# A change to a kernel

A Trainium2 kernel in raw Bass. Each change is traced through the code before it is run; then its result is given, and at the end why.

## The inputs

From the reference program:

~~~python
D_MODEL = 1024
BATCH = 1
SEQ = 256
DEPTH = 2
GRID_W = 64
CTX_LEN = 256
NORM_EPS = 1e-6
ROPE_THETA = 10000.0
Q_BLOCK = 128
GDN_HEADS = 8
GDN_DK = 64
GDN_DV = 64
GDN_CONV = 5
GDN_CHUNK = 64
GDN_QK_W = GDN_HEADS * GDN_DK
GDN_V_W = GDN_HEADS * GDN_DV
MLA_HEADS = 8
MLA_NOPE = 64
MLA_ROPE = 32
MLA_V = 64
MLA_Q_LORA = 256
MLA_KV_LORA = 128
NA_HEADS = 8
NA_DIM = 64
NA_WIN_H = 8
NA_WIN_W = 16
NA_W = NA_HEADS * NA_DIM
GQA_HEADS = 8
GQA_KV_HEADS = 2
GQA_DIM = 64
D_FF = -(-(8 * D_MODEL) // (3 * 256)) * 256
EVEN_SPLITS = (2 * GDN_QK_W + GDN_V_W, GDN_V_W, 2 * GDN_HEADS, 2 * GDN_HEADS, MLA_Q_LORA, MLA_KV_LORA, MLA_ROPE)
ODD_SPLITS = (NA_W, NA_W, NA_W, GQA_HEADS * GQA_DIM, GQA_KV_HEADS * GQA_DIM, GQA_KV_HEADS * GQA_DIM)
IN_EVEN = sum(EVEN_SPLITS)
IN_ODD = sum(ODD_SPLITS)
MIX_EVEN = GDN_V_W + MLA_HEADS * MLA_V
MIX_ODD = NA_W + GQA_HEADS * GQA_DIM
N_EVEN = (DEPTH + 1) // 2
N_ODD = DEPTH // 2
HEAD_DIM = 64
ATTN_WIDTH = D_MODEL // 2
KV_HEADS = 2
def setup_inputs(seed=0):
    out = dict(first_inputs(seed))
    for name, value in second_inputs(seed + 1).items():
        if name != "x":
            out[name + "_2"] = value
    return out
def setup_inputs(seed=0):
    import zlib
    import numpy as np
    out = dict(_drawn_inputs(seed))
    spreads = {}
    factors = {'mla_q_norm': 4.703,
     'mla_kv_norm': 2.98,
     'na_rpb': 12.351,
     'gqa_q_norm': 4.458,
     'gqa_k_norm': 4.477,
     'conv_ln_b_2': 4.665,
     'gdn_out_norm': 2.921}
    for name, (base, spread) in spreads.items():
        noise = np.random.default_rng([zlib.crc32(name.encode()), seed]).standard_normal(out[name].shape)
        drawn = base * np.exp(spread * noise) if base else spread * noise
        out[name] = jnp.asarray(drawn.astype(out[name].dtype))
    for name, factor in factors.items():
        out[name] = (out[name] * factor).astype(out[name].dtype)
    return out
~~~

## The kernel

This version passes the check below. Parts that the changes do not touch are left out, as marked.

~~~python
from contextlib import ExitStack
from dataclasses import dataclass
import concourse.bass as bass
from concourse import mybir
import numpy as np
F32 = mybir.dt.float32
I32 = mybir.dt.int32
ALU = mybir.AluOpType
ACT = mybir.ActivationFunctionType
AX = mybir.AxisListType.X
P = 128
D = 1024
KT = D // P
S = 256
T2 = 2 * S
GRID = 64
FF = 2816
# ... lines 18 to 23 left out
CB = 16
# ... lines 25 to 28 left out
def columns(width, start=0):
    return [list(range(start + P * i, start + P * (i + 1))) for i in range(width // P)]
EVEN_ODD = [0, 2, 4, 6, 1, 3, 5, 7]
# ... lines 32 to 37 left out
def pack_tiles(w, tiles, rows=None):
    rows = np.arange(w.shape[0]) if rows is None else rows
    out = []
    for t in tiles:
        t = np.array(t)
        b = np.zeros((len(rows), P), np.float32)
        b[:, t >= 0] = w[rows][:, t[t >= 0]]
        out.append(b.reshape(-1, P, P))
    return np.concatenate(out)
def pack_rows(w, tiles):
    b = pack_tiles(w, tiles)
    n = len(tiles)
    return np.ascontiguousarray(b.reshape(n, -1, P, P).transpose(1, 0, 2, 3)).reshape(-1, P, P)
def interleaved(a, b, k):
    return np.concatenate([a.reshape(-1, 1, k, P, P), b.reshape(-1, 1, k, P, P)], 1).reshape(-1, P, P)
def in_quarters(a, b, k):
# ... lines 54 to 59 stand in the diff
    out.append(mods[0])
    out.append(pack_tiles(x["w_in_even"][0], even_in_columns()))
    out += mods[1:5]
    kv = x["mla_w_kv_up"][0]
    out.append(pack_tiles(x["mla_w_q_up"][0], [list(range(96 * h, 96 * h + 96)) + [-1] * 32 for h in range(HEADS)]))
    out.append(pack_tiles(kv, [[128 * h + i for h in (2 * j, 2 * j + 1) for i in range(64)] for j in range(4)]))
# ... lines 66 to 69 left out
    for i in range(2):
        if i == 1:
            w = x["w_in_odd"][0]
            out.append(pack_tiles(w, paired(1536)))
            out.append(pack_tiles(w, columns(128, 2048)))
            out.append(pack_tiles(w, columns(512)))
            out.append(pack_tiles(w, columns(512, 512)))
            out.append(pack_rows(w, columns(512, 1024)))
            out.append(pack_rows(w, columns(128, 2176)))
# ... lines 79 to 85 stand in the diff
        out.append(pack_tiles(w, columns(512, o[6])))
        out.append(pack_tiles(w, columns(256, o[7])))
        out.append(pack_rows(w, [list(range(o[5], o[5] + 16)) + [-1] * 112]))
        out.append(pack_tiles(w, [list(range(o[4], o[4] + 64)) * 2]))
        out.append(pack_tiles(w, columns(1024, o[3])))
        out.append(pack_tiles(w, paired(0)))
# ... lines 92 to 98 left out
        rows = np.concatenate([np.array(t) for t in paired(0)] + [np.arange(512, 1024)])
# ... lines 100 to 120 left out
def constant_parts():
# ... lines 122 to 132 left out
    for d in range(2):
        for lv in range(6):
            b = 1 << lv
            lo, hi = (s, t) if d == 0 else (t, s)
# ... lines 137 to 170 left out
    at, out = 0, {}
# ... lines 172 to 199 left out
class Counter:
    def __init__(self, sem):
        self.sem, self.n = sem, 0
    def reserve(self, k):
        b = self.n
        self.n += k
        return b
# ... lines 207 to 210 left out
class Plan:
# ... lines 212 to 221 left out
        self.psum = ctx.enter_context(nc.psum_tensor("banks", [P, 8, 512], F32))
# ... lines 223 to 229 left out
    def counter(self, name):
        if name not in self.counters:
            self.counters[name] = Counter(self.ctx.enter_context(self.nc.semaphore(name)))
        return self.counters[name]
    def c(self, name):
        at, n = self.const_at[name]
        return self.const[:, at:at + n]
    def v(self, name):
        at, n = self.vector_at[name]
# ... lines 239 to 249 left out
    def arrived(self, pe, i):
        c = i // CB
        if c > self.seen_chunk:
            pe.wait_ge(self.chunk_arrived[c % RING].sem, 16 * (c // RING + 1))
            self.seen_chunk = c
    def add(self, **programs):
        self.programs.append(programs)
    def in_turn(self, eng, name):
        sig = self.steps[name]
        def step(ins):
            sig.n += 1
            ins.then_inc(sig.sem, 1)
            eng.wait_ge(sig.sem, sig.n)
            return ins
        return step
def matmul_stage(K, n_m, n_k, rhs, T, evac, deps, who=None, k_ready=None, rows=None, banks=(0, 1, 2, 3), squares=False):
# ... lines 266 to 268 left out
    after = []
# ... lines 270 to 274 left out
    added = K.counter("squares_added")
# ... lines 276 to 310 left out
    K.add(tensor=tensor, scalar=taker("scalar"), vector=sum_squares if squares else taker("vector"))
# ... lines 312 to 317 left out
def token_stage(K, n_k, width, lhs, n_t, evac, deps, banks=(0, 1, 2, 3)):
# ... lines 319 to 322 left out
    def tensor(pe):
        need(pe, deps)
        for k in range(n_k):
            K.arrived(pe, first + k * n)
            for t in range(n_t):
                mm = pe.matmul(K.bank(banks[t], width), lhs(k, t), K.block(first + k * n, n)[:, 0:width], start=(k == 0), stop=(k == n_k - 1))
        mm.then_inc(made.sem, 1)
    def scalar(act):
        act.wait_ge(made.sem, b + 1)
        for t in range(n_t):
            evac(act, t, K.bank(banks[t], width)).then_inc(out.sem, 1)
    K.add(tensor=tensor, scalar=scalar)
    return [(out, e + n_t)]
def scale_stage(K, groups, T, lhs, scale, apply, deps, eps="eps", n_apply=None, src_ready=None, sums=None):
    squared, summed, rooted, applied = (K.counter(n) for n in ("squared", "summed", "rooted", "applied"))
    n = 1 if sums is not None else sum(len(g) for g in groups)
    sq, su, ro = squared.reserve(n if sums is None else 0), summed.reserve(n), rooted.reserve(len(groups))
# ... lines 340 to 368 left out
    def vector(dve):
        step = K.in_turn(dve, "vector")
        for g in range(len(groups)):
            dve.wait_ge(rooted.sem, ro + g + 1)
            r = K.inverse[:, g % 2, 0:T]
            step(dve.reciprocal(r, K.root[:, g % 2, 0:T]))
            apply(dve, g, r, lambda ins: ins.then_inc(applied.sem, 1))
    K.add(scalar=scalar, tensor=tensor, vector=vector)
    return applied, ap, [(applied, ap + (n_apply or len(groups)))]
def modulated_norm(K, h, T, lo, gain, shift, out, deps, src_ready=None):
# ... lines 379 to 387 left out
    applied, ap, ready = scale_stage(K, [[h[:, k, lo:lo + T] for k in range(KT)]], T, K.c("ones"), 1.0 / D, apply, deps, n_apply=KT, src_ready=src_ready)
    if shift is None:
        return (lambda k: [(applied, ap + k + 1)]), ready
    def scalar(act):
        for k in range(KT):
            act.wait_ge(applied.sem, ap + k + 1)
            for hf in halves:
                o = hf * S - lo
                ins = act.activation(out[:, k, o:o + S], out[:, k, o:o + S], ACT.Identity, bias=shift(k, hf))
            ins.then_inc(shifted.sem, 1)
    K.add(scalar=scalar)
# ... lines 399 to 413 left out
    applied, ap, ready = scale_stage(K, [[y[:, k, 0:T] for k in range(KT)]], T, K.c("ones"), 1.0 / D, apply, deps, n_apply=KT, sums=K.sums[:, 0:T])
    return ready, lambda k: [(applied, ap + k + 1)]
class Modulation:
    def __init__(self, K, layer, n, silu, mod, product_bank, turned_bank, row=None):
        self.K, self.layer, self.n, self.silu, self.mod = K, layer, n, silu, mod
        self.banks = product_bank, turned_bank
        self.sig = [K.counter(x) for x in ("mod_product", "mod_kept", "mod_turned", "mod_added")]
        self.at = [x.reserve(1 if i else KT) for i, x in enumerate(self.sig)]
        self.first = [K.next_blocks(16, (self.sig[0], self.at[0] + k + 1)) for k in range(KT)]
        self.row = K.root[:, self.at[1] % 2, :] if row is None else row
    def after(self, i):
        return [(self.sig[i], self.at[i] + (1 if i else KT))]
    def product(self, pe, lo=0, hi=KT):
        if lo == 0:
            need(pe, self.K.silu_ready)
        for k in range(lo, hi):
            for j in range(4):
                self.K.arrived(pe, self.first[k] + 4 * j)
                o = self.K.psum[32 * j:32 * j + 32, self.banks[0], :]
                mm = pe.matmul(o, self.silu[:, k, :], self.K.block(self.first[k] + 4 * j, 4), start=(k == 0), stop=(k == KT - 1))
            mm.then_inc(self.sig[0].sem, 1)
# ... lines 435 to 444 left out
    def add(self, dve):
        need(dve, self.after(2))
        bias = self.K.v("b_mod").rearrange("p (l n j m) -> p l n j m", l=2, n=3, j=4)[:, self.layer, self.n]
        two = self.K.bank(self.banks[1]).rearrange("p (m j c x) -> p j m c x", m=4, j=4, c=2)[:, :, :, :, 0]
        out = self.mod[:, self.layer, 16 * self.n:16 * self.n + 16, :].rearrange("p (j m) c -> p j m c", j=4)
        dve.tensor_tensor(out=out, in0=two, in1=bc(bias, 3, 2), op=ALU.add).then_inc(self.sig[3].sem, 1)
def first_norm(K, h, piece, gains, gain, shift, out, tokens_ready, rest_of_constants):
    counts = {"n_square": KT, "n_sum": 1, "n_root": 1, "n_inverse": 1, "n_unit": KT, "n_gains": 1, "n_by_scalar": KT // 2, "n_by_vector": KT // 2}
    sg = {n: K.counter(n) for n in counts}
    at = {n: sg[n].reserve(c) for n, c in counts.items()}
    r = K.inverse[:, 0, :]
    halves = lambda k: [(out[:, k, hf * S:hf * S + S], gain(k, hf), shift(k, hf)) for hf in range(2)]
    def tensor(pe):
        piece.product(pe, 0, 4)
        for k in range(KT):
            pe.wait_ge(sg["n_square"].sem, at["n_square"] + k + 1)
            mm = pe.matmul(K.bank(5), K.c("ones"), out[:, k, :], start=(k == 0), stop=(k == KT - 1))
        mm.then_inc(sg["n_sum"].sem, 1)
        piece.product(pe, 4, KT)
        piece.turn(pe)
# ... lines 465 to 469 left out
        act.activation(r, K.bank(5), ACT.Sqrt, bias=K.c("eps"), scale=1.0 / D).then_inc(sg["n_root"].sem, 1)
# ... lines 471 to 493 left out
    K.add(tensor=tensor, scalar=scalar, vector=vector)
# ... lines 495 to 498 left out
    def vector(dve):
        need(dve, deps)
        todo(dve, K.in_turn(dve, "vector")).then_inc(sig.sem, 1)
    K.add(vector=vector)
# ... lines 503 to 511 left out
def attention_stage(K, rounds, outs, deps, buf, beside=None):
# ... lines 513 to 515 left out
    sg = {x: K.counter(x) for x in names}
    at = {x: sg[x].reserve(c) for x, c in names.items()}
    by = [i % 4 == 3 for i in range(n)]
    kept = [K.counter("turned_out_by_scalar"), K.counter("turned_out_by_vector")]
    kept_at = [kept[v].reserve(1) + 1 for v in by]
    prob, probT, small, spread = buf
    maximum, total, inverse = small[:, 0:4], small[:, 4:8], small[:, 8:12]
    def hit_kept(eng, i):
        eng.wait_ge(kept[by[i]].sem, kept_at[i])
    def take(eng, i):
# ... lines 526 to 530 left out
        o, ps = probT[:, i % 4, 0:nk, :], K.bank(4 + j, rounds[r].n).rearrange("p (k n) -> p k n", k=nk)
        ins = eng.tensor_copy(o, ps) if by[i] else eng.activation(o, ps, ACT.Copy)
        ins.then_inc(kept[by[i]].sem, 1)
    def tensor(pe):
        need(pe, deps)
        def score(r):
            x = rounds[r]
            ps = [K.bank((2 * r + j) % 4, x.n) for j in range(2)]
# ... lines 539 to 549 left out
        def turn(r):
# ... lines 551 to 605 left out
    def vector(dve):
        for r in range(len(rounds) + 2):
# ... lines 608 to 613 left out
            if r < len(rounds):
# ... lines 615 to 618 left out
                dve.reciprocal(inverse[:, s:s + 2], total[:, s:s + 2]).then_inc(sg["row_inverses"].sem, 1)
                if beside:
                    beside(dve, r)
            if r >= 5 and (r - 2) % 4 == 3:
# ... lines 623 to 626 left out
                ps, iv = (a.rearrange("p (a n) -> p a n", a=o.shape[1]) for a in (K.bank(6), spread))
                dve.tensor_tensor(out=o, in0=ps, in1=iv, op=ALU.mult).then_inc(sg["group_out"].sem, 1)
    K.add(tensor=tensor, scalar=scalar, vector=vector)
    return [(sg["group_out"], at["group_out"] + len(outs))]
def rope_stage(K, items, rot, T, deps, tmp):
    turned, done = K.counter("rotated"), K.counter("roped")
    n = len(items)
    b, e = turned.reserve(n), done.reserve(n)
    def tensor(pe):
        need(pe, deps)
        for i, (x, lo, hi, *_) in enumerate(items):
            if i >= 2:
                pe.wait_ge(done.sem, e + i - 1)
            pe.matmul(K.psum[lo:hi, 4 + i % 2, 0:T], rot[lo:hi, lo:hi], x, start=True, stop=True).then_inc(turned.sem, 1)
    def vector(dve):
        step = K.in_turn(dve, "vector")
        need(dve, deps)
        for i, (x, lo, hi, cos, sin, out) in enumerate(items):
            dve.wait_ge(turned.sem, b + i + 1)
            dve.tensor_tensor(out=tmp[lo:hi, 0, 0:T], in0=K.psum[lo:hi, 4 + i % 2, 0:T], in1=sin, op=ALU.mult)
            step(dve.tensor_tensor(out=tmp[lo:hi, 1, 0:T], in0=x, in1=cos, op=ALU.mult))
            ins = dve.tensor_tensor(out=out, in0=tmp[lo:hi, 0, 0:T], in1=tmp[lo:hi, 1, 0:T], op=ALU.add)
            ins.then_inc(done.sem, 1)
            if i < n - 1:
                dve.wait_ge(done.sem, e + i + 1)
    K.add(tensor=tensor, vector=vector)
    return [(done, e + n)]
def feed_forward(K, u, T, n_f, hidden, tmp, y, deps, k_ready):
# ... lines 655 to 659 left out
    def tensor(pe):
        need(pe, deps)
        for i in range(2 * n_f):
            if i >= 4:
                pe.wait_ge(mixed.sem, h + i // 2 - 1)
            for k in range(KT):
                if i == 0:
                    need(pe, k_ready(k))
                K.arrived(pe, first[i] + k)
                mm = pe.matmul(K.bank(i % 4, T), K.block(first[i] + k), u[:, k, 0:T], start=(k == 0), stop=(k == KT - 1))
            mm.then_inc(made.sem, 1)
    def scalar(act):
        for f in range(n_f):
            act.wait_ge(made.sem, b + 2 * f + 1)
            if f >= 2:
                act.wait_ge(mixed.sem, h + f - 1)
            act.activation(tmp[:, f % 2, 0:T], K.bank(2 * f % 4, T), ACT.Silu).then_inc(gated.sem, 1)
    def vector(dve):
        for f in range(n_f):
            dve.wait_ge(gated.sem, g + f + 1)
            dve.wait_ge(made.sem, b + 2 * f + 2)
            dve.tensor_tensor(out=hidden[:, f, 0:T], in0=K.bank((2 * f + 1) % 4, T), in1=tmp[:, f % 2, 0:T], op=ALU.mult).then_inc(mixed.sem, 1)
    K.add(tensor=tensor, scalar=scalar, vector=vector)
    return matmul_stage(K, KT, n_f, lambda k: hidden[:, k, 0:T], T,
                        lambda e, m, ps: e.activation(y[:, m, 0:T], ps, ACT.Copy), [],
# ... lines 685 to 699 stand in the diff
    def outs(self, p):
        b = [self.K.bank(4 * (p % 2) + i).rearrange("p (i n) -> p i n", i=2) for i in range(4)]
# ... lines 702 to 707 stand in the diff
            dve.wait_ge(sg["f_products"].sem, at["f_products"] + p - 1)
        step = K.in_turn(dve, "vector")
        a11, a21, a12, a22 = (self.quarter(p, i) for i in range(4))
        s1, s2, s3, s4 = self.s[p % 2]
        dve.tensor_tensor(out=s3, in0=a11, in1=a21, op=ALU.subtract)
        step(dve.tensor_tensor(out=s1, in0=a21, in1=a22, op=ALU.add))
        step(dve.tensor_tensor(out=s2, in0=s1, in1=a11, op=ALU.subtract))
        dve.tensor_tensor(out=s4, in0=a12, in1=s2, op=ALU.subtract).then_inc(sg["f_weights"].sem, 1)
    def run(self, deps, k_ready, second_half, meanwhile):
        K, sg, at, H, u, n = self.K, self.sg, self.at, self.H, self.u, self.n
        t1, t2, t3, t4 = self.t
        b11, b21, b12, b22 = (lambda k: u[:, k, 0:S]), (lambda k: u[:, H + k, 0:S]), (lambda k: u[:, k, S:]), (lambda k: u[:, H + k, S:])
        z = self.z
        def tensor(pe):
            need(pe, deps)
            def product(p, i):
                left = {1: 0, 2: 2, 4: 3}.get(i)
                right = {1: b11, 2: b21, 3: b22, 4: lambda k: t4[:, k], 5: lambda k: t1[:, k], 6: lambda k: t2[:, k], 7: lambda k: t3[:, k]}[i]
                if left is not None:
                    K.arrived(pe, self.begin + CB * p)
                if p < 2 and i in (5, 6, 7, 4):
                    pe.wait_ge(sg["f_tokens"].sem, at["f_tokens"] + {7: 1, 5: 2, 6: 3, 4: 4}[i])
                if left is None:
                    pe.wait_ge(sg["f_weights"].sem, at["f_weights"] + p + 1)
                if p >= 2 and i == 1:
                    pe.wait_ge(sg["f_quarters"].sem, at["f_quarters"] + p - 1)
# ... lines 734 to 748 left out
            product(0, 4).then_inc(sg["f_products"].sem, 1)
# ... lines 750 to 753 left out
            product(1, 4).then_inc(sg["f_products"].sem, 1)
            for p in range(2, n):
                for i in (1, 2, 4, 7, 5, 6):
                    product(p, i)
                product(p, 3).then_inc(sg["f_products"].sem, 1)
        def scalar(act):
            for p in range(n):
                act.wait_ge(sg["f_products"].sem, at["f_products"] + p + 1)
                if p:
                    act.wait_ge(sg["f_quarters"].sem, at["f_quarters"] + p)
                act.activation(self.p1, self.outs(p)[1], ACT.Copy).then_inc(sg["f_first"].sem, 1)
                if p % 2 == 0:
                    act.wait_ge(sg["f_quarters"].sem, at["f_quarters"] + p + 1)
                    act.activation(self.hidden[:, p:p + 2, :].rearrange("p f n -> p (f n)"), z[:, 0:4].rearrange("p i n -> p (i n)"), ACT.Silu).then_inc(sg["f_gate"].sem, 1)
        def vector(dve):
            step = K.in_turn(dve, "vector")
            need(dve, k_ready(KT - 1))
            dve.tensor_tensor(out=t3, in0=u[:, H:, S:], in1=u[:, 0:H, S:], op=ALU.subtract).then_inc(sg["f_tokens"].sem, 1)
            dve.tensor_tensor(out=t1, in0=u[:, 0:H, S:], in1=u[:, 0:H, 0:S], op=ALU.subtract).then_inc(sg["f_tokens"].sem, 1)
            dve.wait_ge(sg["f_tokens"].sem, at["f_tokens"] + 2)
            dve.tensor_tensor(out=t2, in0=u[:, H:, S:], in1=t1, op=ALU.subtract).then_inc(sg["f_tokens"].sem, 1)
            dve.wait_ge(sg["f_tokens"].sem, at["f_tokens"] + 3)
            dve.tensor_tensor(out=t4, in0=u[:, H:, 0:S], in1=t2, op=ALU.subtract).then_inc(sg["f_tokens"].sem, 1)
            self.add_weights(dve, 1)
            meanwhile["vector"](dve)
            for p in range(n):
                o = self.outs(p)
                dve.wait_ge(sg["f_first"].sem, at["f_first"] + p + 1)
                if p % 2:
                    dve.wait_ge(sg["f_gate"].sem, at["f_gate"] + p // 2 + 1)
                elif p:
                    dve.wait_ge(sg["f_hidden"].sem, at["f_hidden"] + p // 2)
                step(dve.tensor_tensor(out=z[:, 0:5:4], in0=bc(self.p1, 1, 2), in1=o["2,6"], op=ALU.add))
                step(dve.tensor_tensor(out=z[:, 5], in0=z[:, 4], in1=o[7], op=ALU.add))
                step(dve.tensor_tensor(out=z[:, 1:4:2], in0=z[:, 4:6], in1=bc(o[5], 1, 2), op=ALU.add))
                dve.tensor_tensor(out=z[:, 1:3], in0=z[:, 1:6:4], in1=o["3,4"], op=ALU.add).then_inc(sg["f_quarters"].sem, 1)
                if p % 2:
# ... lines 791 to 801 stand in the diff
    def get(self, *shape):
        n = int(np.prod(shape))
        for r in self.regions:
            if r[1] + n <= r[0].shape[-1]:
                ap = r[0][:, r[1]:r[1] + n]
                r[1] += n
                if len(shape) == 1:
                    return ap
                names = "abcd"[:len(shape)]
                return ap.rearrange(f"p ({' '.join(names)}) -> p {' '.join(names)}", **{x: y for x, y in zip(names, shape)})
        raise ValueError(f"no room for {shape}: {[(r[0].shape, r[1]) for r in self.regions]}")
def bc(ap, axis, n):
    ap = ap.unsqueeze(axis)
    return ap.to_broadcast([n if i == axis else s for i, s in enumerate(ap.shape)])
def delta_stage(K, B, G, pairs, fills, last_gate, deps):
# ... lines 817 to 820 left out
    sg = {n: K.counter(n) for n in per}
    at = {n: sg[n].reserve(c * NP) for n, c in per.items()}
    gram_made, gram_out = K.counter("g_gram"), K.counter("g_gram_out")
    gm, go = gram_made.reserve(4), gram_out.reserve(4)
    E, C, L, X, Y, PR = (B[n] for n in ("E", "C", "L", "X", "Y", "PR"))
# ... lines 826 to 841 left out
    def tensor(pe):
# ... lines 843 to 854 left out
        def rows(j):
            for u in range(2):
                pe.wait_ge(sg["g_a"].sem, at["g_a"] + per["g_a"] * j + u + 1)
                for n in range(2):
                    mm = pe.matmul(heads(2 * u + 1)[halves[n]], K.c("ones")[halves[n], 0:64], E[u][halves[n]], start=True, stop=True)
                mm.then_inc(sg["g_rows"].sem, 1)
# ... lines 861 to 910 left out
        def solve(j):
# ... lines 912 to 914 left out
            for u in range(2):
                ke = C[u].rearrange("p h n -> p (h n)")
# ... lines 917 to 1057 left out
        step = K.in_turn(dve, "vector")
# ... lines 1059 to 1138 left out
    K.add(tensor=tensor, scalar=scalar, vector=vector, gpsimd=gpsimd)
    return [(sg[n], at[n] + per[n] * NP) for n in ("g_o_out", "g_uw_out")] + fills[-1].after(3)
def even_projections(K, R, u, k_ready, qkvT, gate, qd, kvd, kpe, ktok, vtok, pads, conv, narrow, low_squares):
    G = R.gate
# ... lines 1143 to 1145 left out
    NF = 19
    counts = {"e_gates": 1, "e_product": NF, "e_taken": NF, "e_cleared": 1, "e_conv": 12, "e_silu": 12, "e_square": 8, "e_sum": 8, "e_root": 8,
              "e_unit": 8, "e_turned": 8, "e_turn_out": 8, "e_narrow": 1, "e_spread": 1, "e_key": 1, "e_shifted": 1, "e_soft": 1, "e_decay": 1,
              "e_cumsum": 1, "e_diff": 1, "e_factors": 1, "e_last": 1, "e_rows": 1, "e_small": 2, "e_low_square": 2, "e_low_sum": 2, "e_low_root": 2, "e_low": 2}
    sg = {n: K.counter(n) for n in counts}
    at = {n: sg[n].reserve(c) for n, c in counts.items()}
# ... lines 1152 to 1154 left out
    sums = K.bank(7, 256)
# ... lines 1156 to 1311 left out
        step = K.in_turn(dve, "vector")
# ... lines 1313 to 1346 left out
        step(dve.scalar_tensor_tensor(out=soft, in0=x, scalar=0.0, in1=lg, op0=ALU.max, op1=ALU.add))
# ... lines 1348 to 1352 left out
        step(dve.tensor_tensor(out=diff, in0=sums[:, 64:128].rearrange("p (t d h) -> p d t h", t=4, d=2), in1=gc, op=ALU.subtract))
# ... lines 1354 to 1370 left out
    K.add(tensor=tensor, scalar=scalar, vector=vector, gpsimd=gpsimd)
# ... lines 1372 to 1381 left out
    ready = [(sg[n], at[n] + counts[n]) for n in ("e_last", "e_factors", "e_key", "e_unit", "e_turn_out")]
    return ready, [(sg["e_low"], at["e_low"] + 2)], last
def output_norm(K, O, gate, deps):
    squared, summed, rooted, done = (K.counter(n) for n in ("o_square", "o_sum", "o_root", "o_gated"))
    sq, su, ro = (c.reserve(4) for c in (squared, summed, rooted))
    dn = done.reserve(16)
    squares = [K.square[:, 0], K.square[:, 1], K.inverse[:, 0], K.inverse[:, 1]]
    roots = [K.root[:, 0], K.root[:, 1], K.square[:, 0], K.square[:, 1]]
    def tensor(pe):
        for i in range(4):
            pe.wait_ge(squared.sem, sq + i + 1)
            pe.matmul(K.bank(4 + i), K.c("halves"), squares[i], start=True, stop=True).then_inc(summed.sem, 1)
    def scalar(act):
        need(act, deps)
        for i in range(4):
            act.activation(squares[i], O[:, i, :], ACT.Square).then_inc(squared.sem, 1)
        for i in range(4):
            act.wait_ge(summed.sem, su + i + 1)
            act.activation(roots[i], K.bank(4 + i), ACT.Sqrt, bias=K.c("eps"), scale=1.0 / 64).then_inc(rooted.sem, 1)
    def beside(dve, r):
        step = K.in_turn(dve, "vector")
# ... lines 1403 to 1405 left out
        step(dve.scalar_tensor_tensor(out=O[:, i, c], in0=O[:, i, c], scalar=K.v("gdn_out_norm"), in1=roots[i][:, c], op0=ALU.mult, op1=ALU.mult))
        dve.tensor_tensor(out=O[:, i, c], in0=O[:, i, c], in1=gate[:, i, c], op=ALU.mult).then_inc(done.sem, 1)
    K.add(tensor=tensor, scalar=scalar)
    return [(done, dn + 16)], [(rooted, ro + 4)], beside
def even_mixer(K, R, u, k_ready, mod_pieces):
    T = T2
# ... lines 1412 to 1417 left out
    G = R.gate
    ya = Area(R.y)
    B = {"ktok": ya.get(4, 512), "vtok": ya.get(4, 512)}
# ... lines 1421 to 1445 left out
    K.add(gpsimd=clear_states)
    ready = projected + [(zero, z + 1)]
    pairs = (((0, 0), (1, 1)), ((0, 1), (1, 0)), ((0, 2), (1, 3)), ((0, 3), (1, 2)))
    ready = delta_stage(K, B, G, pairs, [mod_pieces.pop(0)(6, 7) for _ in pairs], last_gate, ready)
# ... lines 1450 to 1458 left out
    ready = latent_up(K, qd, kvd, kpe, q, k, values, tmp, ready + low_ready, rooted)
    rounds, outs = [], []
# ... lines 1461 to 1466 left out
    ready = attention_stage(K, rounds, outs, ready, buf, normalise)
    return ready + gdn_ready
def latent_up(K, qd, kvd, kpe, q, k, values, tmp, deps, banks_free):
    counts = {"l_products": 13, "l_taken": 16, "l_key_turned": 1, "l_key": 1, "l_turned": 4, "l_roped": 4}
    sg = {n: K.counter(n) for n in counts}
    at = {n: sg[n].reserve(c) for n, c in counts.items()}
# ... lines 1473 to 1509 left out
    def scalar(act):
# ... lines 1511 to 1513 left out
        for m in range(4):
            act.wait_ge(sg["l_products"].sem, at["l_products"] + HEADS + m + 1)
            act.activation(k[0:64, 2 * m, :], K.bank(m)[0:64], ACT.Copy)
            act.activation(k[0:64, 2 * m + 1, :], K.bank(m)[64:128], ACT.Copy).then_inc(sg["l_taken"].sem, 1)
        act.wait_ge(sg["l_products"].sem, at["l_products"] + 13)
        for t in range(4):
            act.activation(values[:, t], K.bank(t), ACT.Copy).then_inc(sg["l_taken"].sem, 1)
    def vector(dve):
        step = K.in_turn(dve, "vector")
# ... lines 1523 to 1526 left out
        step(dve.tensor_tensor(out=b, in0=x, in1=K.c("mla_cos")[64:96], op=ALU.mult))
# ... lines 1528 to 1538 left out
    def gpsimd(pool):
        pool.wait_ge(sg["l_key"].sem, at["l_key"] + 1)
        pool.dma_start(k[64:96], bc(kpe[64:96, :], 1, HEADS)).then_inc(spread.sem, 16)
    K.add(tensor=tensor, scalar=scalar, vector=vector, gpsimd=gpsimd)
# ... lines 1543 to 1545 left out
def head_squares(K, gq, gk, deps):
    made = K.counter("h_squares")
    b = made.reserve(2)
    def scalar(act):
        need(act, deps)
        act.activation(K.square.rearrange("p i n -> p (i n)"), gq.rearrange("p i n -> p (i n)"), ACT.Square).then_inc(made.sem, 1)
        act.activation(K.inverse[:, 1], gk[:, 0], ACT.Square).then_inc(made.sem, 1)
    K.add(scalar=scalar)
    return [(made, b + 2)]
def head_norms(K, gq, gk, scaled_gain, tmp, squares_made):
    counts = {"h_sums": 1, "h_roots": 1, "h_normed": 2, "h_turned": 1, "h_roped": 1}
    sg = {n: K.counter(n) for n in counts}
    at = {n: sg[n].reserve(c) for n, c in counts.items()}
# ... lines 1559 to 1561 left out
    def sums(pe):
# ... lines 1563 to 1565 left out
        pe.matmul(K.bank(6), K.c("halves"), K.inverse[:, 1], start=True, stop=True).then_inc(sg["h_sums"].sem, 1)
    def scalar(act):
        act.wait_ge(sg["h_sums"].sem, at["h_sums"] + 1)
        act.activation(flat, K.psum[:, 4:6, :].rearrange("p i n -> p (i n)"), ACT.Sqrt, bias=K.c("eps"), scale=1.0 / 64)
        act.activation(K.inverse[:, 0], K.bank(6), ACT.Sqrt, bias=K.c("eps"), scale=1.0 / 64).then_inc(sg["h_roots"].sem, 1)
# ... lines 1571 to 1575 left out
    def vector(dve):
        step = K.in_turn(dve, "vector")
# ... lines 1578 to 1583 left out
        dve.scalar_tensor_tensor(out=gk[:, 0], in0=gk[:, 0], scalar=K.v("gqa_k_norm"), in1=K.inverse[:, 0], op0=ALU.mult, op1=ALU.mult).then_inc(sg["h_normed"].sem, 1)
        dve.wait_ge(sg["h_turned"].sem, at["h_turned"] + 1)
        for i in range(2):
            x, a, b = gq[:, 2 * i:2 * i + 2, :], tmp[:, 0].rearrange("p (j n) -> p j n", j=2), tmp[:, 1].rearrange("p (j n) -> p j n", j=2)
            dve.tensor_tensor(out=a, in0=K.bank(4 + i).rearrange("p (j n) -> p j n", j=2), in1=bc(sin, 1, 2), op=ALU.mult)
            step(dve.tensor_tensor(out=b, in0=x, in1=bc(cos, 1, 2), op=ALU.mult))
            step(dve.tensor_tensor(out=x, in0=a, in1=b, op=ALU.add))
        dve.tensor_tensor(out=tmp[:, 0, 0:S], in0=K.bank(6, S), in1=sin, op=ALU.mult)
        step(dve.tensor_tensor(out=tmp[:, 1, 0:S], in0=gk[:, 0, lat], in1=cos, op=ALU.mult))
# ... lines 1593 to 1599 stand in the diff
    buf = attention_buffers(K, area)
    tmp = area.get(2, T2)
    lat = slice(S, T2)
    r = matmul_stage(K, 4, KT, lambda k: u[:, k, lat], S, lambda e, m, ps: e.activation(gq[:, m, :], ps, ACT.Copy), deps, k_ready=k_ready)
    rk = matmul_stage(K, 1, KT, lambda k: u[:, k, :], T2, lambda e, m, ps: e.activation(gk[:, 0, :], ps, ACT.Copy), [], banks=(7,))
    squares_made = head_squares(K, gq, gk, rk)
# ... lines 1606 to 1611 stand in the diff
    r = token_stage(K, KT, 512, tokens, 4, lambda e, t, ps: e.activation(nv[:, t], ps, ACT.Copy), r)
    r = token_stage(K, KT, P, tokens, 4, lambda e, t, ps: e.activation(gv[:, t], ps, ACT.Copy), r) + roped
    table = R.table
    part = lambda j: slice(64 * j, 64 * j + 64)
    rounds = [Round(q=lambda j, i=i, t=t: nq[part(j), i, t * P:t * P + P], k=lambda j, i=i: nk[part(j), i, :],
                    v=lambda j, kt, i=i: nv[:, kt, 64 * (2 * i + j):64 * (2 * i + j) + 64], n=T2,
# ... lines 1618 to 1621 left out
def bias_load(K, R, rpb, deps):
    loaded = K.counter("bias_loaded")
    lb = loaded.reserve(16 * 4 * HEADS)
    def gpsimd(pool):
        need(pool, deps)
        for r in range(4):
            for h in range(HEADS):
                src = bass.AP(rpb.tensor, rpb.offset + (h * 15 + 7 - r) * 31 + 15 - 63, [[1, 64], [31, 4], [1, 64]])
                pool.dma_start(R.table[64 * (r % 2):64 * (r % 2) + 64, h, r // 2, :].rearrange("p (a b) -> p a b", a=4), src).then_inc(loaded.sem, 16)
    K.add(gpsimd=gpsimd)
    return [(loaded, lb + 16 * 4 * HEADS)]
def bias_window(K, R, deps):
    done = K.counter("bias_ready")
    db = done.reserve(1)
    def vector(dve):
        need(dve, deps)
        step = K.in_turn(dve, "vector")
        flat = R.table.rearrange("p h t (r c) -> p (h t r) c", c=64)
        step(dve.scalar_tensor_tensor(out=flat, in0=flat, scalar=1.0, in1=bc(K.c("window"), 1, 64), op0=ALU.mult, op1=ALU.mult))
        dve.tensor_tensor(out=flat, in0=flat, in1=bc(K.c("outside"), 1, 64), op=ALU.add).then_inc(done.sem, 1)
    K.add(vector=vector)
    return [(done, db + 1)]
def position_tables(K, R, deps):
    a, b = K.counter("angles"), K.counter("sines")
    ab, sb = a.reserve(1), b.reserve(1)
    ang, turns, quarter = R.angle, R.turns, R.quarter
# ... lines 1648 to 1651 left out
    def vector(dve):
        need(dve, deps)
        step = K.in_turn(dve, "vector")
        step(dve.tensor_copy(ang, R.positions))
        step(dve.tensor_scalar(ang, ang, K.c("dsa_freq"), None, ALU.mult))
        step(dve.tensor_scalar(turns, ang, 1.0 / two_pi, 12582912.0, ALU.mult, ALU.add))
        step(dve.tensor_scalar(turns, turns, 12582912.0, None, ALU.subtract))
        for part in (c1, c2, c3):
            step(dve.scalar_tensor_tensor(out=ang, in0=turns, scalar=-part, in1=ang, op0=ALU.mult, op1=ALU.add))
        dve.tensor_scalar(ang, ang, 3.1415925, -3.1415925, ALU.min, ALU.max).then_inc(a.sem, 1)
    def scalar(act):
        act.wait_ge(a.sem, ab + 1)
        K.in_turn(act, "scalar")(act.activation(quarter, ang, ACT.Abs))
        act.activation(R.dsa_sin, ang, ACT.Sin)
        act.activation(R.dsa_cos, quarter, ACT.Sin, bias=K.c("half_pi"), scale=-1.0).then_inc(b.sem, 1)
    K.add(vector=vector, scalar=scalar)
    return [(b, sb + 1)]
def sparse_mixer(K, R, layer, u, deps, k_ready):
# ... lines 1670 to 1681 left out
    sums = [area.get(2, 16 + S) for _ in range(4)]
# ... lines 1683 to 1692 left out
    whole = [ki] + [qi[:, i:i + 2, :] for i in (0, 2, 4, 6)] + [q[:, i:i + 2, :] for i in (0, 2)] + [kk]
    needs = [8] + [tiles.index(("qi", i + 1)) + 1 for i in (0, 2, 4, 6)] + [tiles.index(("q", i + 1)) + 1 for i in (0, 2)] + [21]
    turn_bank = [2, 7, 7, 2, 2, 7, 2, 7]
    counts = {"in_product": len(tiles), "in_taken": len(tiles), "in_cleared": 1, "in_rotated": 8, "in_roped": 8, "in_dots": 8, "in_relu": 8,
# ... lines 1697 to 1851 left out
    def vector(dve):
# ... lines 1853 to 1865 left out
        def pool_windows():
# ... lines 1867 to 1874 left out
            for n, s in enumerate(sums):
                rows, m = slice(64 * (n % 2), 64 * (n % 2) + 64), n // 2
# ... lines 1877 to 1946 left out
    ready = [(sg[n], at[n] + counts[n]) for n in ("in_masks", "in_roped", "in_taken", "in_small_out")]
    part = lambda j: slice(64 * j, 64 * j + 64)
# ... lines 1949 to 1954 left out
def program(nc, weights, const, vectors, x, p_in, rows, rpb, positions, out, const_at, vector_at, n_blocks):
    with ExitStack() as ctx:
# ... lines 1957 to 1986 left out
        def load(act):
            act.dma_start(K.vec, vectors).then_inc(vectors_loaded.sem, 16)
            for dst, src in ((h.rearrange("p k n -> p (k n)"), x), (K.const[:, 0:n_first], const[:, 0:n_first]),
                             (R.rows, rows.to_broadcast([P, 32])), (R.positions, positions.to_broadcast([P, S]))):
                act.dma_start(dst, src).then_inc(loaded.sem, 16)
# ... lines 1992 to 2005 left out
        def gain_products(layer, slots):
            def todo(dve, step):
                for s in slots:
                    name, part = (("g_pre_mix", 1), ("g_post_mix", 2), ("g_pre_ffn", 4), ("g_post_ffn", 5))[s]
# ... lines 2010 to 2022 left out
        kr = first_norm(K, h, Modulation(K, 0, 0, silu, mod, 4, 6), gain_products(0, (0,)), gain(0, 0), shift(0, 0), u, have, rest_of_constants)
# ... lines 2024 to 2029 left out
        last_piece = pieces[4](6, 7, K.inverse[:, 1])
        K.add(tensor=lambda pe: last_piece.product(pe, 0, 1))
        fa = Area(R.arena, R.extra, K.square.rearrange("p i n -> p (i n)"))
        wide_hidden, quarters, s0 = fa.get(22, T2), fa.get(6, S), [fa.get(4 * P) for _ in range(4)]
        s1, first_out = [fa.get(4 * P) for _ in range(4)], fa.get(S)
        token_sums = [y[:, 2 * i:2 * i + 2, :].rearrange("p k n -> p (k n)").rearrange("p (k n) -> p k n", k=4) for i in range(4)]
        wide = WideFeedForward(K, u, FF // P, wide_hidden, token_sums, (s0, s1), quarters, first_out)
# ... lines 2037 to 2043 stand in the diff
                kr, _ = modulated_norm(K, h, T2, 0, gain(1, 0), shift(1, 0), u, [], tiles)
# ... lines 2045 to 2051 stand in the diff
            kr, _ = modulated_norm(K, h, T, lo, gain(layer, 2), shift(layer, 3), u, [], tiles)
            if layer == 0:
# ... lines 2054 to 2069 stand in the diff
                r = feed_forward(K, u, T, FF // P, hidden, tmp, y, [], kr)
            r, tiles = residual(K, h, T, lo, y, gain(layer, 3), r)
        lat = h[:, :, S:T2]
        pT = R.u[:, KT * S:KT * S + 4 * S].rearrange("p (l k n) -> p l k n", l=2, k=2)
        p_ready = K.counter("ple_loaded")
        pb = p_ready.reserve(16)
# ... lines 2076 to 2083 left out
        for layer in range(2):
            def plain(name, layer=layer):
                return lambda k, hf: K.v(name)[:, 8 * layer + k:8 * layer + k + 1]
            kr, _ = modulated_norm(K, h, S, S, plain("norm_mix_pre"), None, u2, [], tiles)
# ... lines 2088 to 2090 left out
            kr, _ = modulated_norm(K, h, S, S, plain("norm_mlp_pre"), None, u2, [], tiles)
            hidden = R.arena[:, 0:FF2 // P * S].rearrange("p (k n) -> p k n", n=S)
# ... lines 2093 to 2097 left out
            def squares(dve, base=base, hidden=hidden):
                for m in range(FF2 // P):
                    dve.wait_ge(made.sem, base + m + 1)
                    dve.tensor_tensor(out=hidden[:, m, :], in0=hidden[:, m, :], in1=hidden[:, m, :], op=ALU.mult).then_inc(sqd.sem, 1)
            K.add(vector=squares)
            r = matmul_stage(K, KT, FF2 // P, lambda k, hidden=hidden: hidden[:, k, :], S, lambda e, m, ps: e.activation(y2[:, m, :], ps, ACT.Copy), r,
                             k_ready=lambda k, qb=qb: [(sqd, qb + k + 1)], squares=True)
# ... lines 2105 to 2147 left out
def kernel(**inputs):
# ... lines 2149 to 2165 left out
    rows = np.concatenate([x["gdn_a_log"][0][:, EVEN_ODD].reshape(1, 16), x["gdn_dt_bias"][0][:, EVEN_ODD].reshape(1, 16)], 1)
# ... lines 2167 to 2175 left out
~~~

## The check

Each version is built for the chip and then run in the instruction-level simulator with its race detector on. The run must end, and the outputs must be finite and agree with the reference within bounds. A version can fail by a data race, a semaphore race, a deadlock, NaN or inf, wrong values, a read of memory that it has not written, or a refusal by the build. The simulator fills memory that was never written with NaN and refuses most reads of bytes that still belong to an earlier tile. The race detector takes semaphore waits and drains, with what follows from them, as order. Queue order serves between TensorE's matmuls and transposes, except in the row-tile case below; on another engine it does not order a compute instruction's write after an earlier compute instruction's read, whatever the distance. It also counts as data races, when nothing orders them, two engines on one PSUM bank and 32-partition quadrant, reads included; two matmuls from different row tiles of one tiling mode into one bank and quadrant; and two Pool instructions in which different Q7 cores both read or both write the same 16 partitions, the cores being counted from each operand's start partition. A wait on an engine's compute instruction covers its earlier compute instructions. Most reads of SBUF or PSUM bytes last written under another tensor's name are refused, padding included.

## Change 1, to the kernel above

~~~diff
--- before.py
+++ after.py
@@ -54,6 +54,10 @@
     def quarters(w):
         return w.reshape(-1, 2, 2, k // 2, P, P).transpose(0, 2, 1, 3, 4, 5).reshape(-1, 1, 2 * k, P, P)
     return np.concatenate([quarters(a), quarters(b)], 1).reshape(-1, P, P)
+def down_in_quarters(w, groups=3, size=4):
+    m, k = w.shape[0], w.shape[1]
+    w = np.concatenate([w, np.zeros((m, 2 * groups * size - k, P, P), np.float32)], 1)
+    return w.reshape(m // 2, 2, groups, size, 2, P, P).transpose(0, 2, 4, 1, 3, 5, 6).reshape(-1, P, P)
 def weight_blocks(x):
     out = []
     mods = [pack_rows(x["w_mod"][i], columns(2048, 2048 * n)) for i in range(2) for n in range(3)]
@@ -79,7 +83,8 @@
             rows = np.concatenate([np.arange(512)] + [np.array(t) for t in paired(512)])
             out.append(pack_tiles(x["w_out_odd"][0], columns(D), rows))
         out.append((in_quarters, interleaved)[i](pack_tiles(x["w_ffn_gate"][i], columns(FF)), pack_tiles(x["w_ffn_up"][i], columns(FF)), KT))
-        out.append(pack_tiles(x["w_ffn_down"][i], columns(D)))
+        down = pack_tiles(x["w_ffn_down"][i], columns(D))
+        out.append(down if i else down_in_quarters(down.reshape(KT, FF // P, P, P)))
     for i in range(2):
         w = x["w_in_2"][i]
         o = [0, 512, 640, 768, 1792, 1856, 1872, 2384]
@@ -685,15 +690,16 @@
                         k_ready=lambda k: [(mixed, h + k + 1)], banks=(4, 5, 6, 7), squares=True)
 class WideFeedForward:
     H = KT // 2
+    GROUPS = 3
     def __init__(self, K, u, n_f, hidden, token_sums, sums, quarters, first_out):
         self.K, self.u, self.n = K, u, n_f
         self.hidden, self.t, self.s, self.z, self.p1 = hidden, token_sums, sums, quarters, first_out
-        counts = {"f_weights": n_f, "f_tokens": 4, "f_products": n_f, "f_first": n_f, "f_quarters": n_f, "f_gate": n_f // 2, "f_hidden": n_f // 2}
+        counts = {"f_weights": n_f + 12, "f_tokens": 8, "f_products": n_f + 12, "f_first": n_f + 4, "f_quarters": n_f + 4, "f_early": 4, "f_gate": n_f // 2, "f_hidden": n_f // 2}
         self.sg = {c: K.counter(c) for c in counts}
         self.at = {c: self.sg[c].reserve(x) for c, x in counts.items()}
         self.begin = K.taken
         assert self.begin % CB == 0
-        for p in range(n_f):
+        for p in range(n_f + self.GROUPS * KT // 2):
             K.next_blocks(CB, (self.sg["f_products"], self.at["f_products"] + p + 1))
     def quarter(self, p, i):
         return self.K.block(self.begin + CB * p + self.H * i, self.H)
@@ -702,6 +708,7 @@
         return {1: b[0][:, 0], 2: b[1][:, 0], 6: b[1][:, 1], 7: b[2][:, 0], 5: b[2][:, 1], 3: b[3][:, 0], 4: b[3][:, 1], "2,6": b[1], "3,4": b[3]}
     def add_weights(self, dve, p):
         K, sg, at = self.K, self.sg, self.at
+        assert p < self.n + 12
         c = self.begin // CB + p
         dve.wait_ge(K.chunk_arrived[c % RING].sem, 16 * (c // RING + 1))
         if p >= 2:
@@ -791,11 +798,113 @@
                     dve.wait_ge(sg["f_quarters"].sem, at["f_quarters"] + p + 1)
                     x = self.hidden[:, p - 1:p + 1, :].rearrange("p f n -> p (f n)")
                     dve.tensor_tensor(out=x, in0=x, in1=z[:, 0:4].rearrange("p i n -> p (i n)"), op=ALU.mult).then_inc(sg["f_hidden"].sem, 1)
-                if p + 2 < n:
-                    self.add_weights(dve, p + 2)
+                self.add_weights(dve, p + 2)
         K.add(tensor=tensor, scalar=scalar, vector=vector)
-        ready = lambda k: [(sg["f_hidden"], at["f_hidden"] + k // 2 + 1)]
-        return ready, [(sg["f_quarters"], at["f_quarters"] + n - 1)]
+    def down(self, y, t2, t3, t4):
+        K, sg, at, n, z, hidden = self.K, self.sg, self.at, self.n, self.z, self.hidden
+        h = hidden.rearrange("p (i j) (c n) -> p i j c n", j=2, c=2)
+        b11, b12, b21, b22 = h[:, :, 0, 0], h[:, :, 0, 1], h[:, :, 1, 0], h[:, :, 1, 1]
+        t1 = b12
+        NI = self.n // 2
+        rows = lambda g: range(4 * g, min(4 * g + 4, NI))
+        right = {1: lambda i: b11[:, i], 2: lambda i: b21[:, i], 3: lambda i: b22[:, i], 4: t4, 5: lambda i: t1[:, i],
+                 6: lambda i: t2[:, i], 7: lambda i: t3[:, i]}
+        banks = lambda j: self.outs(j)
+        squares = [K.inverse[:, 1], K.root[:, 0]]
+        most, squared, added, kept = (K.counter(x) for x in ("products", "squared", "squares_added", "taken_out_by_scalar"))
+        mo, sq0, ad, ke = most.reserve(4), squared.reserve(8), added.reserve(8), kept.reserve(4)
+        def tensor(pe):
+            def product(j, g, i):
+                p = n + 3 * j + g
+                left = {1: 0, 2: 2, 4: 3}.get(i)
+                if left is not None:
+                    K.arrived(pe, self.begin + CB * p)
+                else:
+                    pe.wait_ge(sg["f_weights"].sem, at["f_weights"] + p + 1)
+                if j == 0 and g == 0 and i in (7, 5, 6, 4):
+                    pe.wait_ge(sg["f_tokens"].sem, at["f_tokens"] + 4 + {7: 1, 5: 2, 6: 3, 4: 4}[i])
+                if i == 1 and g == 0:
+                    pe.wait_ge(sg["f_quarters"].sem, at["f_quarters"] + n + j - 1)
+                a = self.quarter(p, left) if left is not None else self.s[p % 2][{5: 0, 6: 1, 7: 2, 3: 3}[i]]
+                for x, r in enumerate(rows(g)):
+                    if j == 0 and i in (1, 2):
+                        pe.wait_ge(sg["f_hidden"].sem, at["f_hidden"] + r + 1)
+                    opens = g == 0 and x == 0 and i in (1, 2, 7, 3)
+                    mm = pe.matmul(banks(j)[i], a[:, x * P:x * P + P], right[i](r), start=opens, stop=(r == NI - 1), skip_group_check=True)
+                return mm
+            for i in (1, 2):
+                for g in range(3):
+                    product(0, g, i)
+            product(0, 0, 3)
+            product(0, 1, 3)
+            for j in range(4):
+                for g in range(3):
+                    if j:
+                        product(j, g, 1)
+                        product(j, g, 2)
+                    if g < 2:
+                        for i in (7, 5, 6):
+                            product(j, g, i)
+                        if j:
+                            product(j, g, 3)
+                        product(j, g, 4).then_inc(sg["f_products"].sem, 1)
+                    else:
+                        product(j, g, 7)
+                        product(j, g, 5)
+                        product(j, g, 6).then_inc(most.sem, 1)
+                        product(j, g, 3)
+                        product(j, g, 4).then_inc(sg["f_products"].sem, 1)
+        def scalar(act):
+            for j in range(4):
+                act.wait_ge(most.sem, mo + j + 1)
+                act.wait_ge(sg["f_quarters"].sem, at["f_quarters"] + n + j)
+                act.activation(self.p1, banks(j)[1], ACT.Copy).then_inc(sg["f_first"].sem, 1)
+                act.wait_ge(sg["f_early"].sem, at["f_early"] + j + 1)
+                if j:
+                    act.wait_ge(added.sem, ad + 2 * j)
+                sq = [x.rearrange("p (i n) -> p i n", i=2) for x in squares]
+                act.activation(sq[0], z[:, 0:4:3], ACT.Square).then_inc(squared.sem, 1)
+                act.wait_ge(sg["f_quarters"].sem, at["f_quarters"] + n + j + 1)
+                act.activation(sq[1][:, 0], z[:, 2], ACT.Square)
+                act.activation(sq[1][:, 1], z[:, 1], ACT.Square).then_inc(squared.sem, 1)
+                act.activation(y[:, 2 * j:2 * j + 2, :].rearrange("p m n -> p (m n)"), z[:, 0:4].rearrange("p i n -> p (i n)"), ACT.Copy).then_inc(kept.sem, 1)
+        def vector(dve):
+            step = K.in_turn(dve, "vector")
+            dve.wait_ge(sg["f_hidden"].sem, at["f_hidden"] + NI)
+            whole = lambda t: t[:, 0:NI]
+            dve.tensor_tensor(out=t3, in0=b22, in1=b12, op=ALU.subtract).then_inc(sg["f_tokens"].sem, 1)
+            dve.wait_ge(sg["f_tokens"].sem, at["f_tokens"] + 5)
+            dve.tensor_tensor(out=t1, in0=b12, in1=b11, op=ALU.subtract).then_inc(sg["f_tokens"].sem, 1)
+            dve.wait_ge(sg["f_tokens"].sem, at["f_tokens"] + 6)
+            dve.tensor_tensor(out=t2, in0=b22, in1=t1, op=ALU.subtract).then_inc(sg["f_tokens"].sem, 1)
+            dve.wait_ge(sg["f_tokens"].sem, at["f_tokens"] + 7)
+            for part in self.t4_parts:
+                lo, hi, dst = part
+                ins = dve.tensor_tensor(out=dst, in0=b21[:, lo:hi], in1=t2[:, lo:hi], op=ALU.subtract)
+            ins.then_inc(sg["f_tokens"].sem, 1)
+            for j in range(4):
+                for g in range(2 if j == 0 else 0, 3):
+                    self.add_weights(dve, n + 3 * j + g)
+                o = banks(j)
+                dve.wait_ge(sg["f_first"].sem, at["f_first"] + n + j + 1)
+                if j:
+                    dve.wait_ge(kept.sem, ke + j)
+                step(dve.tensor_tensor(out=z[:, 0:5:4], in0=bc(self.p1, 1, 2), in1=o["2,6"], op=ALU.add))
+                step(dve.tensor_tensor(out=z[:, 5], in0=z[:, 4], in1=o[7], op=ALU.add))
+                dve.tensor_tensor(out=z[:, 1:4:2], in0=z[:, 4:6], in1=bc(o[5], 1, 2), op=ALU.add).then_inc(sg["f_early"].sem, 1)
+                dve.wait_ge(sg["f_early"].sem, at["f_early"] + j + 1)
+                dve.wait_ge(sg["f_products"].sem, at["f_products"] + n + 3 * j + 3)
+                dve.tensor_tensor(out=z[:, 1:3], in0=z[:, 1:6:4], in1=o["3,4"], op=ALU.add).then_inc(sg["f_quarters"].sem, 1)
+                for i in range(2):
+                    dve.wait_ge(squared.sem, sq0 + 2 * j + i + 1)
+                    if j or i:
+                        dve.wait_ge(added.sem, ad + 2 * j + i)
+                        ins = dve.tensor_tensor(out=K.sums, in0=K.sums, in1=squares[i], op=ALU.add)
+                    else:
+                        ins = dve.tensor_copy(K.sums, squares[i])
+                    ins.then_inc(added.sem, 1)
+        K.add(tensor=tensor, scalar=scalar, vector=vector)
+        return [(added, ad + 8)]
 class Area:
     def __init__(self, *regions):
         self.regions = [[r, 0] for r in regions]
@@ -1593,7 +1702,7 @@
         dve.tensor_tensor(out=gk[:, 0, lat], in0=tmp[:, 0, 0:S], in1=tmp[:, 1, 0:S], op=ALU.add).then_inc(sg["h_roped"].sem, 1)
     K.add(tensor=sums, scalar=scalar, vector=vector)
     return turns, [(sg["h_roped"], at["h_roped"] + 1)]
-def odd_mixer(K, R, u, deps, k_ready, table_ready):
+def odd_mixer(K, R, u, deps, k_ready, table_loaded):
     area = Area(R.arena, R.y)
     nq, gq, nk, gk = area.get(4, S), area.get(4, S), area.get(4, T2), area.get(1, T2)
     nv, gv = area.get(4, 512), area.get(4, P)
@@ -1606,6 +1715,7 @@
     r = matmul_stage(K, 4, KT, lambda k: u[:, k, lat], S, lambda e, m, ps: e.activation(nq[:, m, :], ps, ACT.Copy, scale=0.125), r)
     scaled_gain = K.small[:, 12:13]
     turns, roped = head_norms(K, gq, gk, scaled_gain, tmp, squares_made)
+    table_ready = bias_window(K, R, table_loaded)
     r = matmul_stage(K, 4, KT, lambda k: u[:, k, :], T2, lambda e, m, ps: e.activation(nk[:, m, :], ps, ACT.Copy), r)
     K.add(tensor=turns)
     tokens = lambda k, t: u[:, k, t * P:t * P + P]
@@ -2037,7 +2147,6 @@
         r, tiles = residual(K, h, T2, 0, y, gain(0, 1), r)
         K.add(vector=lambda dve: wide.add_weights(dve, 0))
         K.add(tensor=lambda pe: last_piece.product(pe, 1, 6))
-        table_ready = []
         for layer in range(2):
             T, lo = (T2, 0) if layer == 0 else (S, S)
             if layer == 1:
@@ -2045,7 +2154,7 @@
                 full = R.arena
                 R.arena = full[:, 0:10820]
                 R.mixed = full[:, 10820:10820 + KT * S].rearrange("p (k n) -> p k n", k=KT)
-                r = odd_mixer(K, R, u, r, kr, table_ready)
+                r = odd_mixer(K, R, u, r, kr, table_loaded)
                 R.arena = full
                 r = matmul_stage(K, KT, KT, lambda k: R.mixed[:, k, :], S, lambda e, m, ps: e.activation(y[:, m, 0:S], ps, ACT.Copy), r, squares=True)
                 r, tiles = residual(K, h, S, S, y, gain(1, 1), r)
@@ -2054,16 +2163,18 @@
                 K.add(tensor=lambda pe: last_piece.product(pe, 6, 8), scalar=last_piece.keep)
             if layer == 0:
                 R.table = R.m.rearrange("p (h t n) -> p h t n", h=HEADS, t=2)
-                table_loaded = bias_load(K, R, rpb, r)
             else:
                 R.angle, R.turns, R.quarter, R.dsa_sin, R.dsa_cos = (R.m[:, 2048 + S * i:2048 + S * i + S] for i in range(5))
                 R.positions_ready = position_tables(K, R, r)
             if layer == 0:
-                ready, banks_free = wide.run([], kr, last_piece.after(1), {"tensor": last_piece.turn, "vector": last_piece.add, "done": last_piece.after(3)})
+                wide.run([], kr, last_piece.after(1), {"tensor": last_piece.turn, "vector": last_piece.add, "done": last_piece.after(3)})
                 gain_stage(K, last_piece.after(3), gain_products(1, (0, 1, 2, 3)))
-                table_ready.extend(bias_window(K, R, table_loaded))
-                r = matmul_stage(K, KT, FF // P, lambda k: wide_hidden[:, k, :], T2, lambda e, m, ps: e.activation(y[:, m, :], ps, ACT.Copy), banks_free,
-                                 k_ready=ready, squares=True)
+                mf, uf = R.m, R.u
+                third, second = (a[:, 0:11 * S].rearrange("p (i n) -> p i n", n=S) for a in (mf, uf))
+                rest = [a[:, 11 * S:16 * S].rearrange("p (i n) -> p i n", n=S) for a in (mf, uf)] + [K.inverse[:, 0:1, 0:S]]
+                wide.t4_parts = [(0, 5, rest[0]), (5, 10, rest[1]), (10, 11, rest[2])]
+                r = wide.down(y, second, third, lambda i: rest[i // 5][:, i % 5])
+                table_loaded = bias_load(K, R, rpb, r)
             else:
                 fa = Area(R.arena)
                 hidden, tmp = fa.get(22, T), fa.get(2, T)
~~~

### Trace

1. Hunks in order.
 - `down_in_quarters`: pads the down weight from 22 to 24 k-tiles and reorders it.
 - `weight_blocks`: layer 0 down goes from 176 to 192 blocks.
 - `WideFeedForward.__init__`: 34 chunks; larger `f_weights`, `f_tokens`, `f_products`, `f_first`, `f_quarters`; new `f_early`.
 - `add_weights`: an assert. In `run`, `add_weights(dve, p + 2)` becomes unconditional, and the return value is dropped.
 - `down`: new tensor, scalar and vector programs over banks 0-7, `s`, `z`, `p1`, `y`, `K.sums`, `K.inverse`, `K.root[:,0]`, `R.m`, `R.u`.
 - `odd_mixer`: `bias_window` moves into it.
 - `program`: `bias_load` moves behind `down`; `matmul_stage` goes.

2. Weight layout. The reshape is (4, 2, 3, 4, 2, P, P); transpose (0,2,4,1,3,5,6) gives (j, g, k', m', row). Quarter 0 is k'=0,m'=0 (A11), 1 is A21, 2 is A12, 3 is A22. `a11, a21, a12, a22 = (self.quarter(p, i) ...)` agrees, with four blocks each (H=4). One (j,g) is 16 blocks, one chunk, and p = n+3j+g follows the packing order. The old size was 11 chunks and the new is 12, so later blocks keep their alignment modulo 16. `range(n_f + 3*8//2)` is 34 chunks, contiguous with gate/up as in `out`.

3. Algebra. With the s map {5: s1, 6: s2, 7: s3, 3: s4}: t1=b12-b11, t2=b22-t1, t3=b22-b12, t4=b21-t2. z0=P1+P2, z4=P1+P6, z5=z4+P7, z1=z4+P5, z3=z5+P5, then z1+=P3, z2=z5+P4. These are C11, C12, C21, C22 in z0..z3. The `y[:, 2j:2j+2]` copy places C11,C12 in tile 2j and C21,C22 in 2j+1. `h` splits k-tiles as (i, j), so b21 is the odd tile and first token half; this matches k'. Group 2 has rows 8,9,10; x=3 is padding and no matmul reads it. Squares: z0,z3 fill halves 0,1, and z2,z1 fill halves 0,1. Correct per token.

4. Accumulation bits. Does the half-bank partner survive? A start clears the whole 2 KiB bank on the written quadrants, and a matmul without it overwrites where the bit is clear (the Trainium skill, PSUM page). Bank 1: P2 opens, P6 comes later with no start. Bank 2: P7 opens, then P5. Bank 3: P3 opens, then P4. For j=0 the order is 1,1,1,2,2,2,3,3, then 7,5,6,4 for g=0 and g=1 and 7,5,6,3,4 for g=2, and for j>0 it is 1,2,7,5,6,3,4. Every opener with g=0,x=0 precedes its partner, and no second opener follows. Closed.

5. Bank reuse. j=0 takes banks 0-3, last used by p=20; the wait is `n + j - 1` = 21, the count after p=20. j=1 takes banks 4-7, waiting for 22 (p=21). j=2 waits for 23, the evacuation of j=0. j=3 waits for 24. The quarters increment follows `f_first` and the two `step` waits, so all readers are covered. While scalar reads bank 0 and vector reads banks 1 and 2 after `most`/`f_first`, the tensor engine writes only P3 and P4 in bank 3 of that set, then the other set. Vector reads bank 3 only after `f_products` n+3j+3. No collision.

6. Weight sums. Calls are p=0, 1, then 2..23 in `run`, then 24 for j=0 and 25..33: 34 calls, 34 reserved. p=22 waits for `f_products` 21, p=23 for 22, p=24 for 23. Count 23 is product (0,0,4), after (0,0,3),(0,0,7),(0,0,5),(0,0,6), so `s[0]` is free. p=27 waits for 26, that is (1,0), which needs `f_weights` 26, already given, and quarters 22. p=33 waits for 32, (3,0), needing weights 32. No cycle.

7. Chunks. Does the ring stall? j=0 reads chunks 22, 23 and 24 for P1 before 22 is released. That needs at least three slots; the RING value is in left-out lines, so this stays unsettled by the print. `arrived` sees 22, 23, 24 once, later calls skip. All quarter reads of a chunk precede its own `f_products` increment, the vector's reads included through `f_weights`.

8. Token sums. `f_hidden` 11 is reached after `f_first` 22, hence after `f_products` 22, so every `run` read of u has ended before t2 is written into `R.u`. t3 goes to `R.m`, whose table load is now behind `down`. t1 overwrites b12 after the wait for 5; no matmul reads b12 raw, and P1, P2, P3 read b11, b21, b22. t2 waits for 6, t4 for 7. Tensor waits are 4+{1,2,3,4}, matching. The three t4 pieces are 5+5+1 rows; `rest[i // 5][:, i % 5]` for i=10 gives `K.inverse[:,0]`. `R.m` and `R.u` both hold 4096 = 16·256 (the table is 8·2·256; u is 8·512). Only the last t4 piece increments, and that covers the earlier ones.

9. z and p1. p1 is rewritten after quarters n+j, past its reader. z writes of j wait for `kept` ke+j. Square of z0,z3 runs beside the vector write of z1,z2: different elements, and the third write (z1,z3) precedes through `f_early`. Square of z2,z1 waits for quarters. For j=0, z was last read by scalar under `f_gate` and by vector under `f_hidden`, both waited for.

10. Sums. `squares[0]` is `K.inverse[:,1]`, the row of `last_piece`; its tensor read lies in `run`, before `most`. `squares[1]` is `K.root[:,0]`, whose norm readers precede u. Rewrites wait for `added` ad+2j. Vector: j=0,i=0 copies, i=1 waits for ad+1, ..., the last reaches ad+8.

11. Is the last `y` copy covered, as `added` does not follow it? `squared` is incremented before that copy. In the residual, vector waits for `rooted`, a scalar compute instruction later than the copy; a wait on an engine's compute instruction covers its earlier compute instructions. `apply` comes after that wait in `scale_stage`. The residual's own lines are left out, but it passes `sums=`. Earlier `y` contents, the run's token sums, were last read by products before `f_products` 22. Closed.

12. Bias table. `bias_load` waits for ad+8, which follows `f_products` n+12, so t3 and t4 reads of `R.m` have ended. `bias_window` sits on vector after `head_norms` and waits only for the Pool DMAs, which need only `added`; no loop through `turns`. Its result still reaches `odd_mixer` as `table_ready`, named before its use. `table_loaded` is set in layer 0 and used in layer 1.

13. Operands. Each vector add takes at most one PSUM input. All start at partition 0. Matmuls write 256 columns in one bank. Vector writes go to SBUF. `most`, `squared`, `squares_added` and `taken_out_by_scalar` are incremented by one engine each here; their other users are partly left out.

14. Weighing. No fault is found in values, order, banks or reservations. The riskiest new access is the write of t2 and t4 over `R.u` and `R.m`, closed by `dve.wait_ge(sg["f_hidden"].sem, at["f_hidden"] + NI)` before and by `added` ad+8 after. What remains is the unseen ring depth and semaphore total. A pass is the forecast.

Verdict before the run: it passes the check (chance of passing: 82 in 100).

### Result

The version passed the check. It also gave the right result on a Trainium2 chip.

## Why change 1 passed

A near version failed with a data race:

~~~text
RaceCondition: Single-core race (core 0)
WRITE(squares) without proper synchronization with prior op READ(squares) which is PE instruction #4487, but this WRITE is only synchronized with PE instructions through #4486.
Prior Instruction I-11102 :  PE Matmult wait:S[f_weights]>=28 out=[dt.float32@banks_set+3584:[[4096, 128], [1, 256]]] in=[dt.float32@arena_set+8960:[[14916, 128], [1, 256]], dt.float32@squares_set:[[1024, 128], [1, 128]]] start_tensor_calc=False stop_tensor_calc=False tile_size=(128, 128) tile_position=(0, 0) 
[cut]
~~~

From that version to this one:

~~~diff
--- before.py
+++ after.py
@@ -811,4 +811,5 @@
                  6: lambda i: t2[:, i], 7: lambda i: t3[:, i]}
         banks = lambda j: self.outs(j)
+        squares = [K.inverse[:, 1], K.root[:, 0]]
         most, squared, added, kept = (K.counter(x) for x in ("products", "squared", "squares_added", "taken_out_by_scalar"))
         mo, sq0, ad, ke = most.reserve(4), squared.reserve(8), added.reserve(8), kept.reserve(4)
@@ -829,5 +830,5 @@
                     if j == 0 and i in (1, 2):
                         pe.wait_ge(sg["f_hidden"].sem, at["f_hidden"] + r + 1)
-                    opens = g == 0 and x == 0 and i in (1, 2, 7, 3 if j == 0 else 4)
+                    opens = g == 0 and x == 0 and i in (1, 2, 7, 3)
                     mm = pe.matmul(banks(j)[i], a[:, x * P:x * P + P], right[i](r), start=opens, stop=(r == NI - 1), skip_group_check=True)
                 return mm
@@ -862,5 +863,5 @@
                 if j:
                     act.wait_ge(added.sem, ad + 2 * j)
-                sq = [K.square[:, i].rearrange("p (i n) -> p i n", i=2) for i in range(2)]
+                sq = [x.rearrange("p (i n) -> p i n", i=2) for x in squares]
                 act.activation(sq[0], z[:, 0:4:3], ACT.Square).then_inc(squared.sem, 1)
                 act.wait_ge(sg["f_quarters"].sem, at["f_quarters"] + n + j + 1)
@@ -899,7 +900,7 @@
                     if j or i:
                         dve.wait_ge(added.sem, ad + 2 * j + i)
-                        ins = dve.tensor_tensor(out=K.sums, in0=K.sums, in1=K.square[:, i], op=ALU.add)
+                        ins = dve.tensor_tensor(out=K.sums, in0=K.sums, in1=squares[i], op=ALU.add)
                     else:
-                        ins = dve.tensor_copy(K.sums, K.square[:, i])
+                        ins = dve.tensor_copy(K.sums, squares[i])
                     ins.then_inc(added.sem, 1)
         K.add(tensor=tensor, scalar=scalar, vector=vector)
~~~

The easiest break is where the squares of the output go. The passing code builds the fast feed-forward's area as `Area(R.arena, R.extra, K.square.rearrange(...))`, so weight sums can lie inside `K.square`. `down` signals `most` at `product(j, g, 6)`, then still issues products 3 and 4; product 3 reads the weight sum s4. Scalar's first Square waits for `most`, not for that product.

The near version wrote these squares to `K.square[:, i]`. Its message names PE #4487, reading `squares_set` from offset 0, with the write ordered only through #4486. The read waits for `f_weights` 28, so p = 27, j = 1, g = 2. Bank offset 3584 is bank 7, and arena offset 8960 is b22 of row 8: the first matmul of product 3. #4486 is then likely the last of product 6, which carries `most`.

`squares = [K.inverse[:, 1], K.root[:, 0]]` removes the overlap. t4's last row uses `K.inverse[:, 0:1, 0:S]`, the other row. The rule comes from the message and the code.

The same diff also corrects `opens`. With 4 opening for j above 0, after product 3 had written the bank, the PSUM page says product 3's bits would be cleared and its partial sum overwritten. The near version carried that fault too, but its message reports only the race, so no run shown here bears the second fault out.

The trace in hindsight. Right outcome, with reasons that close most risks but not the central one. Step 10 decides this case. It clears earlier readers of `K.inverse[:,1]` and `K.root[:,0]`, but never says that `K.square` holds weight sums still read after `most`, which is why those rows matter. Step 4 does close the second difference, the opener of bank 3. Step 14 names the writes over `R.u` and `R.m` as riskiest; the near run shows the tighter spot. Step 7 left the ring depth open and step 14 the semaphore total; the pass settles both for this version. Step 11 rested partly on left-out residual lines, step 13 on unseen users of the shared counters.

To carry over. When a signal is moved ahead of the last matmuls of a group so that evacuation starts early, check every scratch row written after it against the operands those remaining matmuls still read, including areas carved out of a buffer with another name.
